# A change to a kernel

A Trainium2 kernel in Tile. Each change is traced through the code before it is run; then its result is given, and at the end why.

## The inputs

From the reference program:

~~~python
D_MODEL = 1024
BATCH = 1
SEQ = 1024
DEPTH = 1
HEAD_DIM = 64
D_ATTN = D_MODEL // 2
D_RWKV = D_MODEL - D_ATTN
D_MIX = D_ATTN + D_RWKV
N_ATTN_HEADS = D_ATTN // HEAD_DIM
N_RWKV_HEADS = D_RWKV // HEAD_DIM
DILATED_BRANCHES = ((128, 1), (512, 4), (2048, 16))
Q_BLOCK = 128
LORA_DECAY = 32
LORA_AAA = 32
LORA_MV = 32
LORA_GATE = 96
D_FF = 4 * D_MODEL
NORM_EPS = 1e-6
GN_EPS = 64e-5
N_SHIFT = 3 * D_RWKV + LORA_DECAY + LORA_AAA + LORA_GATE
N_COLS_FIRST = 3 * D_ATTN + N_SHIFT
N_COLS_REST = N_COLS_FIRST + LORA_MV
kernel_name = "hybrid_dilated_attn_rwkv7_sandwich"
_drawn_inputs = setup_inputs
def setup_inputs(seed: int = 0) -> dict:
    key = jax.random.key(seed)
    ks = iter(jax.random.split(key, 40))
    f32 = jnp.float32
    nrm = lambda shape, scale: jax.random.normal(next(ks), shape, f32) * scale
    gain = lambda shape: 1.0 + nrm(shape, 0.05)
    L1 = DEPTH - 1
    return {
        "x": nrm((BATCH, SEQ, D_MODEL), 1.0),
        "norm_mix_pre": gain((DEPTH, D_MODEL)),
        "norm_mix_post": gain((DEPTH, D_MODEL)),
        "norm_ffn_pre": gain((DEPTH, D_MODEL)),
        "norm_ffn_post": gain((DEPTH, D_MODEL)),
        "w_in_first": nrm((D_MODEL, N_COLS_FIRST), D_MODEL ** -0.5),
        "w_in_rest": nrm((L1, D_MODEL, N_COLS_REST), D_MODEL ** -0.5),
        "mu_shift": jax.random.uniform(next(ks), (DEPTH, N_SHIFT), f32),
        "mu_shift_mv": jax.random.uniform(next(ks), (L1, LORA_MV), f32),
        "attn_out_gain": gain((DEPTH, D_ATTN)),
        "decay_w0": jax.random.uniform(next(ks), (DEPTH, D_RWKV), f32, -5.0, 0.0),
        "decay_up": nrm((DEPTH, LORA_DECAY, D_RWKV), 0.5 * LORA_DECAY ** -0.5),
        "aaa_a0": nrm((DEPTH, D_RWKV), 0.1),
        "aaa_up": nrm((DEPTH, LORA_AAA, D_RWKV), 0.5 * LORA_AAA ** -0.5),
        "mv_v0": nrm((L1, D_RWKV), 0.5),
        "mv_up": nrm((L1, LORA_MV, D_RWKV), 0.5 * LORA_MV ** -0.5),
        "gate_up": nrm((DEPTH, LORA_GATE, D_RWKV), LORA_GATE ** -0.5),
        "k_k": 0.85 + nrm((DEPTH, D_RWKV), 0.1),
        "k_a": 1.0 + nrm((DEPTH, D_RWKV), 0.1),
        "r_k": nrm((DEPTH, N_RWKV_HEADS, HEAD_DIM), 0.1),
        "gn_w": gain((DEPTH, D_RWKV)),
        "gn_b": nrm((DEPTH, D_RWKV), 0.02),
        "w_out": nrm((DEPTH, D_MIX, D_MODEL), D_MIX ** -0.5),
        "w_ffn_up": nrm((DEPTH, D_MODEL, D_FF), D_MODEL ** -0.5),
        "w_ffn_down": nrm((DEPTH, D_FF, D_MODEL), D_FF ** -0.5),
    }
def setup_inputs(seed=0):
    import zlib
    import numpy as np
    out = dict(_drawn_inputs(seed))
    spreads = {}
    factors = {'decay_up': 5.252, 'aaa_a0': 3.836, 'gn_w': 3.302, 'gn_b': 8.0}
    for name, (base, spread) in spreads.items():
        noise = np.random.default_rng([zlib.crc32(name.encode()), seed]).standard_normal(out[name].shape)
        drawn = base * np.exp(spread * noise) if base else spread * noise
        out[name] = __import__('jax').numpy.asarray(drawn.astype(out[name].dtype))
    for name, factor in factors.items():
        out[name] = (out[name] * factor).astype(out[name].dtype)
    return out
~~~

## The kernel

This version passes the check below. Parts that the changes do not touch are left out, as marked.

~~~python
import math
import numpy as np
import concourse.bass as bass
import concourse.tile as tile
from concourse import mybir
F32 = mybir.dt.float32
F32R = mybir.dt.float32r
I32 = mybir.dt.int32
AF = mybir.ActivationFunctionType
OP = mybir.AluOpType
AX = mybir.AxisListType
PSUM = bass.MemoryType.PSUM
DRAM = bass.MemoryType.DRAM
P = 128
S = 1024
D = 1024
KB = D // P
# ... lines 18 to 26 left out
WAIT = {'mrg1.0': 26.0, 'mrg1.3': 4.0, 'mrg2.0': 15.5, 'mrg3.0': 19.5, 'vo3_1': 10.5, 'pre1.0': 9.5, 'e0': 14.5, 'mrg0.0': 29.5, 'vo0_1': 18.5, 'pre3.0': 7.0, 'ab0': 13, 'ab1': 5.0, 'norm3': 3, 'norm2': 3.5, 'vo1_0': 6, 'pre0.0': 6.5, 'vo0_0': 13.0, 'mrg1.2': 5.0, 'vo2_1': 9.5, 'pre2.0': 9.0, 'vo1_1': 6.5, 'vo2_0': 8.0, 'vo3_0': 12.0, 'mrg3.1': 3.5, 'e2': 1, 'c2.2': 1, 'pre1.3': 4, 'T4': 1, 'mrg3.3': 1, 'e4': 1.0, 'VU3': 5.5, 'c3.1': 4.0, 'c6.2': 1.5, 'EO1_1': 1, 'PE4': 5.0, 'e1.0': 2.5, 'e5': 2.5, 'pre2': 0, 'EO0_1': 2, 'e6.0': 0, 'VU7': 1.5, 'ab0.0': 1.5, 'T5': 1, 'e7': 6, 'VU1': 5, 'ab5.0': 4, 'e6': 1.0, 'c4.0': 1, 'EO4_0': 11.0, 'e5.0': 0, 'ab2.0': 2.5, 'c1.1': 2.0, 'e3': 1.5, 'EO5_1': 5, 'VU4': 7.5, 'c1.2': 1, 'ab4': 0, 'e7.0': 2.5, 'EO5_0': 2.5, 'c5.2': 1, 'c2.1': 2.5, 'T1': 5, 'ab3': 0, 'pre1': 0, 'pre2.1': 0, 'mrg2.2': 4, 'c0': 4, 'EO2_1': 3, 'e1': 0}
PRI = (300, 600, 3500, 2500)
# ... lines 29 to 31 left out
def hybrid_kernel(tc, x, par, cst, strip, win, wup_lora, gup, gnwb, grow, wout, wup, wdown, out, dbg=None):
    nc = tc.nc
    PE, V, A, G = nc.tensor, nc.vector, nc.scalar, nc.gpsimd
    dbg = dbg or {}
    def mm(o, lhsT, rhs, start=True, stop=True):
        return PE.matmul(o, lhsT, rhs, start=start, stop=stop, skip_group_check=True)
    def mm3(o, lh, ll, rh, rl, start, stop):
        mm(o, lh, rh, start, False)
        mm(o, ll, rh, False, False)
        mm(o, lh, rl, False, stop)
    with (
        tc.tile_pool(name="const", bufs=1) as cp,
        tc.tile_pool(name="stage", bufs=2) as stg,
        tc.tile_pool(name="small", bufs=2) as sm,
        tc.tile_pool(name="psum", bufs=2, space=PSUM) as ps,
        tc.tile_pool(name="dram", bufs=1, space=DRAM) as dp,
        tc.tile_pool(name="top", bufs=1, side="right") as tp,
    ):
# ... lines 50 to 54 left out
        ident = c[:, CC_ID:CC_ID + 128]
        bone = c[:, CC_BONE:CC_BONE + 2]
        mask = c[:, CC_MASK:CC_MASK + 128].rearrange("p (a t) -> p a t", a=2)
        def rsqrt(y, xin, n, nm, tg=""):
# ... lines 59 to 77 left out
            V.tensor_tensor(m, m, v_, OP.mult)
            V.scalar_tensor_tensor(y, m, 1.5, y, OP.add, OP.mult)
        r_d = dp.tile([S, 512], F32, name="r_d")
        a_d = dp.tile([P, 4, S], F32, name="a_d")
        rd_d = dp.tile([4, 4, 2, 2, P], F32, name="rd_d")
        g_d = dp.tile([S, 512], F32, name="g_d")
        x_d = dp.tile([S, D], F32, name="x_d")
        u_d = [dp.tile([P, 16 * 512], F32, name=f"u_d{i}") for i in range(7)]
        t_d = dp.tile([2, 512, S], F32, name="t_d")
# ... lines 87 to 92 stand in the diff
        z_d = [dp.tile([32, 4160], F32, name=f"z_d{i}") for i in range(2)]
        zp_d = dp.tile([8, 64, 2, 4, 2, 64], F32, name="zp_d")
        left = tc.tile_pool(name="hT", bufs=1)
        hpool = left.__enter__()
# ... lines 97 to 103 stand in the diff
            raw = stg.tile([P, KB, P], F32, name=f"wr_{nm}", tag="wr", bufs=3)
            E.dma_start(raw, src)
            hi = stg.tile([P, KB, P], F32R, name=f"wh_{nm}", tag="wh")
            lo = stg.tile([P, KB, P], F32R, name=f"wl_{nm}", tag="wl")
            A.activation(hi, raw, AF.Copy)
            return raw, hi, lo
        wslab = lambda i: win[i].rearrange("p (k m) -> p k m", k=KB)
        def proj_mm(nm, hf, hi, lo):
            pz = ps.tile([P, 512], F32, name=f"z_{nm}_{hf}", tag="z")
            ts = slice(hf * 512, hf * 512 + 512)
# ... lines 114 to 116 left out
        def proj(nm, blk, evac):
            raw, hi, lo = load_w(wslab(blk), nm)
# ... lines 119 to 126 left out
        with tc.tile_pool(name="xin", bufs=1, side="right") as xp:
# ... lines 128 to 133 left out
            def stat_x(u):
                for t in (2 * u, 2 * u + 1):
                    sq = xp.tile([P, D], mybir.dt.bfloat16, name=f"xsq{t}", tag="sq")
# ... lines 137 to 140 left out
            def turn_x(u):
                tt = slice(u * 256, u * 256 + 256)
                for q in range(4):
                    tag = "wwabcyww"[4 * (u % 2) + q]
                    pt = ps.tile([P, 2, 256], F32, name=f"xT{u}_{q}", tag=tag, bufs=2 if tag == "w" else 1)
# ... lines 146 to 178 left out
            def low2(hf):
                pz = ps.tile([P, 512], F32, name=f"z_L2_{hf}", tag="z")
                ts = slice(hf * 512, hf * 512 + 512)
# ... lines 182 to 225 left out
            th = l0.tile([32, S], F32, name="th")
# ... lines 227 to 255 left out
        def lora():
# ... lines 257 to 269 left out
            for b in range(4):
                for q, T_ in ((0, TW), (1, TA)):
# ... lines 272 to 280 left out
                        tl2 = cm
                    out_.append((t_d[q, b * P:(b + 1) * P, :], tl2))
                    if len(out_) > 1:
                        nc.sync.dma_start(*out_.pop(0))
                    yield 0.5, 1.5
            yield 0.0, 3.0
            nc.sync.dma_start(*out_.pop(0))
        def gate():
            for t in range(8):
# ... lines 290 to 296 stand in the diff
        def d_full(d, h):
            v = d[h * 16:h * 16 + 16]
            return bass.AP(tensor=v.tensor, offset=v.offset, ap=[[64, 64], [4160, 16], [1, 64]])
        def d_blk(d):
            v = d[0:32]
            return bass.AP(tensor=v.tensor, offset=v.offset, ap=[[1040, P], [64, 16], [1, 16]])
        R = {}
        own = (slice(0, 64), slice(64, 128))
        lo, hi = own
# ... lines 306 to 308 left out
        def t5(name, tag, bufs=1):
            return R["p"].tile([P, 512], F32, name=name, tag=tag, bufs=bufs)
        def bank(name, tag, shape=(P, 8, 64), bufs=1):
            return ps.tile(list(shape), F32, name=name, tag=tag, bufs=bufs)
        def norms(p):
            pst = bank(f"pst{p}", "a", (P, 512))
            for f in range(2):
                k_ = KR[4 + p, f]
                sq = t5(f"sq{p}_{f}", "Rt", 2)
# ... lines 318 to 331 left out
        def pre_pair(p):
            col = lambda base: pr[:, base + p:base + p + 1]
            PcL, BON, n2, T = R["PcL"], R["BON"], N2.pop(p), IN.pop(p)
# ... lines 335 to 422 left out
        def merge(p):
            N, zd = Ns.pop(p), z_d[p % 2]
            t16 = lambda nm, tag, bufs=1: R["p"].tile([P, 16, 64], F32, name=f"{nm}{p}", tag=tag, bufs=bufs)
            Z, X, W = t16("Z", "Z"), t16("X", "VU"), t16("W", "Zq", 2)
# ... lines 427 to 530 left out
        def unit_c(n):
            T1, T2 = st.pop(n)
            HV = HVs[n]
            Y = Ys[n] = t5(f"Y{n}", "Y", 2)
            for c_ in range(2):
# ... lines 536 to 545 left out
                VU = VUs[n]
# ... lines 547 to 550 left out
                if n < 7 or c_ == 0:
                    dst = HV[lo, 1] if c_ == 0 else HVs[n + 1][lo, 0]
# ... lines 553 to 556 left out
        def unit_g(n):
            if n == 0:
                R["gwb"] = [R["p"].tile([P, 512], F32, name=f"gw{q}", tag=f"gw{q}") for q in range(2)]
                for q in range(2):
                    nc.sync.dma_start(R["gwb"][q], gnwb[q:q + 1, :].to_broadcast([P, 512]))
            ts = slice(n * P, (n + 1) * P)
# ... lines 563 to 566 left out
            Y = Ys.pop(n)
            ysq = t5(f"ysq{n}", "ysq")
            A.activation(ysq, Y, AF.Square)
            vr = sm.tile([P, 8], F32, name=f"vr{n}", tag="vr")
            rs = sm.tile([P, 8], F32, name=f"rs{n}", tag="rs")
            V.tensor_reduce(vr, c8(ysq), axis=AX.X, op=OP.add)
            V.tensor_scalar(vr, vr, 1.0 / DH, GN_EPS, op0=OP.mult, op1=OP.add)
            rsqrt(rs, vr, 8, f"gn{n}", "g")
            V.tensor_tensor(c8(bv), c8(bv), bc(R["BON"][:, n].rearrange("p q h -> p (q h)"), 64), OP.mult)
            V.tensor_tensor(bv, bv, R["gwb"][1], OP.add)
            V.tensor_tensor(c8(Y), c8(Y), bc(rs, 64), OP.mult)
# ... lines 578 to 585 stand in the diff
            pv = bank(f"pv{p}_{hf}", "y")
            for t in range(4):
                PE.transpose(fl(pv[:, 2 * t:2 * t + 2]), zt_[:, t * P:(t + 1) * P], ident)
# ... lines 589 to 596 stand in the diff
            for d, src in ((v_d, vt), (vc_d, vc)):
                nc.sync.dma_start(d[hf * 512:hf * 512 + 512, p * P:(p + 1) * P].rearrange("(t q) m -> q t m", q=P),
                                  src.rearrange("p (t m) -> p t m", t=4))
            yield 0.0, 2.5
# ... lines 601 to 606 stand in the diff
                        last[0] = sm.tile([P, 1], F32, name=f"car_{nm}", tag="carry")
                    shift_evac(zt_, pz, hf, pr[:, PC_MU + i:PC_MU + i + 1], mu1[:, i:i + 1], last[0])
                else:
                    A.activation(zt_, pz, AF.Copy)
                if i < 8:
                    KR[i, hf] = zt_
# ... lines 613 to 619 stand in the diff
                j = next((j for j, t in enumerate(todo) if t[3] is None or t[3] in done), None)
                if j is None:
                    return None
                u = todo.pop(j)
                raw, hi_, lo_ = load_w(wslab(2 + u[1]), u[0], A)
                for q in (slice(0, 4), slice(4, 8)):
                    V.tensor_tensor(lo_[:, q], raw[:, q], hi_[:, q].bitcast(F32), OP.subtract)
                return u, hi_, lo_
            nxt = None
            while todo or nxt:
                nxt = nxt or pick()
                if not nxt:
                    yield None
                    continue
                (nm, i, shift, _), hi_, lo_ = nxt
                nxt = pick()
                ev = proj_spill(nm, i, shift)
                for hf in range(2):
                    pz = ps.tile([P, 512], F32, name=f"z_{nm}_{hf}", tag="z")
                    ts = slice(hf * 512, hf * 512 + 512)
                    for k in range(KB):
                        mm3(pz, hi_[:, k, :], lo_[:, k, :], hT[:, 0, k, ts], hT[:, 1, k, ts], k == 0, k == KB - 1)
# ... lines 642 to 651 stand in the diff
                    if all(x[0] in done for x in map(pre, j[2])):
                        jobs.remove(j)
                        live.append([max([done[x] + d for x, d in map(pre, j[2])] + [0.0]) + WAIT.get(j[0], j[3]), j, None, 0, ()])
                live.sort(key=lambda e: order[e[1][0]])
                for e in live:
                    if e[0] <= now and all(x in done and done[x] + d <= now for x, d in e[4]):
                        if e[2] is None:
                            e[2] = e[1][1]()
                        with tc.high_priority(offset=e[1][4]):
                            got = next(e[2], None)
                        if got is None:
                            done[e[1][0]] = now
                            live.remove(e)
                        else:
                            now += got[0]
                            e[0] = now + WAIT.get(f"{e[1][0]}.{e[3]}", got[1])
                            e[3] += 1
                            if len(got) > 2 and got[2]:
                                done[got[2]] = now
# ... lines 671 to 684 stand in the diff
            R["ctx"] = tc.tile_pool(name="rwkv", bufs=1, side="right")
            R["p"] = R["ctx"].__enter__()
            R["PcL"] = R["p"].tile([64, 16, 4, 2], F32, name="PcL")
            R["BON"] = R["p"].tile([P, 8, 4, 2], F32, name="BON")
            yield 0.0, 0.0
        def open_tr():
            R["TR"] = [trp.tile([P, 2, 4, 2, 2, 64], F32, name=f"TR{i}", tag=f"TR{i}") for i in range(2)]
            for i in range(2):
                G.memset(R["TR"][i][hi].rearrange("p c q h s m -> p (c q h) s m")[:, :, 1, :], 0.0)
            yield 0.0, 0.0
        todo = [(f"{n}{p}", 4 * j + p, True, need if p > 1 else None) for p in range(4)
# ... lines 696 to 699 left out
        jobs = [("lora", lora, [], 8.0, 0), ("open", open_units, ["lora"], 0.0, 0)]
# ... lines 701 to 711 left out
        jobs.append(("tr", open_tr, ["gate"], 0.0, 0))
        vos = [f"vo{p}_{hf}" for p in range(4) for hf in range(2)]
        for n in range(8):
            jobs.append((f"ld{n + 4}", lambda n=n: unit_ld(n), {0: ["pre3", "tr"], 1: ["P0"], 2: ["mrg3"], 3: ["P1"]}.get(n, [f"P{n - 2}"]), 0.0 if n else 3.0, PRI[1]))
            jobs.append((f"zl{n}", lambda n=n: unit_zl(n), [f"e{n - 2}"] if n > 1 else ["mrg3"], 0.0 if n > 1 else 3.0, PRI[1]))
            jobs.append((f"hv{n}", lambda n=n: unit_hv(n), vos + ([f"C{n - 2}"] if n > 1 else ["pre3"]), 1.0, PRI[2]))
            jobs.append((f"vu{n}", lambda n=n: unit_vu(n), vos + ([f"C{n - 2}"] if n > 1 else ["mrg3"]), 1.0, PRI[2]))
            jobs.append((f"ab{n}", lambda n=n: unit_ab(n, st), [f"ld{n + 4}"] + ([f"C{n - 2}"] if n > 1 else []), 0.0, PRI[1]))
            jobs.append((f"e{n}", lambda n=n: unit_e(n, st), [(f"h{n}", 1.0), f"zl{n}"] + ([f"e{n - 1}"] if n else []), 0.0, PRI[1]))
# ... lines 721 to 729 stand in the diff
        w2_ctx = tc.tile_pool(name="w2", bufs=4, side="right")
        w2p = w2_ctx.__enter__()
        at_ctx = tc.tile_pool(name="attn", bufs=2, side="right")
# ... lines 733 to 820 stand in the diff
            nc.sync.dma_start(raw, wout[k * P:(k + 1) * P, :])
            w = WO[k] = pool.tile([P, 2, D], F32R, name=f"WO{k}", tag=tag, bufs=4)
            if k < 4:
                ga = pr[:, PC_GATT + k:PC_GATT + k + 1]
                A.activation(w[:, 0], raw, AF.Copy, scale=ga)
                V.scalar_tensor_tensor(w[:, 1], raw, ga, w[:, 0].bitcast(F32), OP.mult, OP.subtract)
# ... lines 827 to 861 stand in the diff
            mx = stg.tile([P, 2, 4, P], F32R, name=f"mxr{t}", tag="wh")
            A.activation(mx[:, 0], pt, AF.Copy)
            V.tensor_tensor(mx[:, 1], pt, mx[:, 0].bitcast(F32), OP.subtract)
            return mx
        def half_a(t):
            m = mp.tile([P, 4, P], F32, name=f"ma{t}", tag="ma")
            nc.sync.dma_start(m, a_d[:, :, (t ^ 1) * P:(t ^ 1) * P + P])
            mx = stg.tile([P, 2, 4, P], F32R, name=f"mxa{t}", tag="wl")
            A.activation(mx[:, 0], m, AF.Copy)
            V.tensor_tensor(mx[:, 1], m, mx[:, 0].bitcast(F32), OP.subtract)
            return mx
        def half_mm(t, pm, mx, k0, first, last):
            for n in range(2):
                ns = slice(n * 512, n * 512 + 512)
                for k in range(4):
                    w = WO[k0 + k]
                    mm3(pm[n], mx[:, 0, k], mx[:, 1, k], w[:, 0, ns], w[:, 1, ns], first and k == 0, last and k == 3)
        def mix_x1(t, pm, y=None):
            tt = slice(t * P, (t + 1) * P)
            xt = stg.tile([P, D], F32, name=f"xr{t}", tag="wr", bufs=3)
            nc.sync.dma_start(xt, x[tt, :])
            st = sm.tile([P, 8], F32, name=f"st{t}", tag="st", bufs=4)
# ... lines 884 to 890 stand in the diff
                for n in range(2):
                    V.scalar_tensor_tensor(src[n], pm[n], sa[:, 1, t:t + 1], src[n], OP.mult, OP.add)
            for n in range(2):
                A.activation(jm, src[n], AF.Square, accum_out=st[:, 2 + n:3 + n])
            V.tensor_tensor(st[:, 2:3], st[:, 2:3], st[:, 3:4], OP.add)
            if joint:
                V.tensor_tensor(st[:, 2:3], st[:, 2:3], sa[:, 3, t:t + 1], OP.mult)
            rstd1(st[:, 4:5], st[:, 2:3], f"m{t}")
            if joint:
                V.tensor_tensor(st[:, 4:5], st[:, 4:5], sa[:, 1, t:t + 1], OP.mult)
            for n in range(2):
                ns = slice(n * 512, n * 512 + 512)
# ... lines 903 to 912 left out
        def mix_h2(t, yg, between=None):
            h = t // 4
            qs = slice((t % 4) * P, (t % 4 + 1) * P)
            f = lambda z: z[:, :, qs]
            pt = []
            for q in range(2):
                pt.append(ps.tile([P, 4, P], F32, name=f"h2t{t}_{q}", tag="cy"[q], bufs=1))
# ... lines 920 to 923 left out
            if h == 0:
                for q in range(2):
                    last = V.tensor_tensor(HB[q, 0][:, 1, :, qs], pt[q], HB[q, 0].bitcast(F32)[:, 0, :, qs], OP.subtract)
                return last
            B11, B21 = HB[0, 0].bitcast(F32), HB[1, 0].bitcast(F32)
            V.tensor_tensor(f(T1), pt[0], B11[:, 0, :, qs], OP.subtract)
            V.tensor_tensor(f(T1), f(T1), B11[:, 1, :, qs], OP.subtract)
            V.tensor_tensor(f(T2), pt[1], f(T1), OP.subtract)
            if between:
                between()
            V.tensor_tensor(HB[1, 1][:, 1, :, qs], pt[1], HB[1, 1].bitcast(F32)[:, 0, :, qs], OP.subtract)
            V.tensor_tensor(f(T3), f(T2), B11[:, 0, :, qs], OP.subtract)
            V.tensor_tensor(f(T3), f(T3), B11[:, 1, :, qs], OP.subtract)
            V.tensor_tensor(f(T4), B21[:, 0, :, qs], f(T2), OP.subtract)
# ... lines 938 to 952 stand in the diff
        V.tensor_reduce(sa[:, 0, :], pq, axis=AX.X, op=OP.add)
        V.tensor_scalar(sa[:, 0, :], sa[:, 0, :], 1.0 / 512, NORM_EPS, op0=OP.mult, op1=OP.add)
        rsqrt(sa[:, 1, :], sa[:, 0, :], 8, "a", "wa")
        V.tensor_tensor(sa[:, 2, :], sa[:, 0, :], sa[:, 1, :], OP.mult)
        V.tensor_tensor(sa[:, 3, :], sa[:, 1, :], sa[:, 1, :], OP.mult)
        at_ctx.__exit__(None, None, None)
        if "A" in dbg:
            nc.sync.dma_start(dbg["A"], a_d)
        h2_ctx = tc.tile_pool(name="h2", bufs=1, side="right")
        h2p = h2_ctx.__enter__()
        HB = {(q, h): h2p.tile([P, 2, 4, 512], F32R, name=f"HB{q}{h}") for q, h in ((0, 0), (1, 0), (1, 1))}
        T2, T1, T3, T4 = (h2p.tile([P, 4, 512], F32, name=f"T{k}", tag="T", bufs=5) for k in (2, 1, 3, 4))
        ygs = {}
        ax = {0: half_a(ORD[0])}
        pms[0] = pm_new(ORD[0], "ww")
        pms[1] = pm_new(ORD[1], "bc")
        pe_order = tc.manual_schedule(engines={mybir.EngineType.PE})
# ... lines 970 to 987 left out
        def bank(nm, tag):
            return ps.tile([P, 512], F32, name=nm, tag=tag, bufs=2 if tag in "zw" else 1)
        def split_w(raw, nm, E=V, pool=None):
            w = (pool or w2p).tile([P, 2, D], F32R, name=f"wo{nm}", tag="w2" if pool is None else "wx", bufs=4 if pool is None else 3)
# ... lines 992 to 995 left out
        def up_raw(cb, nm):
            raw = stg.tile([P, D], F32, name=f"wr_up{nm}", tag="wr", bufs=3)
# ... lines 998 to 1000 left out
            s21 = stg.tile([P, D], F32, name=f"s21_{j}", tag="wh")
# ... lines 1002 to 1028 left out
        TS = {k: [t] for k, t in ((2, T2), (1, T1), (3, T3), (4, T4))}
        early_, late = slice(0, 384), slice(384, 512)
        for k, v in TS.items():
            v.append(tp.tile([P, 4, 512], F32R, name=f"T{k}h", tag="woA", bufs=4))
            A.activation(v[1][:, :, early_], v[0][:, :, early_], AF.Copy)
        def t_low(k, qs, E):
            raw, hi, lo = TS[k]
            E.tensor_tensor(lo[:, :, qs], raw[:, :, qs], hi.bitcast(F32)[:, :, qs], OP.subtract)
        new_low = lambda k: TS[k].append(h2p.tile([P, 4, 512], F32R, name=f"T{k}l", tag="T", bufs=5))
# ... lines 1038 to 1041 left out
        raw = up_raw(4, "e2")
        W1[2] = [stg.tile([P, D], F32R, name=f"w12{q}", tag=("wh", "wl")[q]) for q in range(2)]
        A.activation(W1[2][0], raw, AF.Copy)
        V.tensor_tensor(W1[2][1], raw, W1[2][0].bitcast(F32), OP.subtract)
        def t2_late():
            A.activation(TS[2][1][:, :, late], T2[:, :, late], AF.Copy)
            t_low(2, late, V)
        mix_h2(ORD[7], ygs.pop(7), t2_late)
        up_first(2, W1[2])
        for k in (1, 3, 4):
            A.activation(TS[k][1][:, :, late], TS[k][0][:, :, late], AF.Copy)
            new_low(k)
# ... lines 1054 to 1059 stand in the diff
            def evac(nm, src, add=None):
                u = fp.tile([P, 512], F32, name=f"u{nm}", tag="uq", bufs=8)
                r = fp.tile([P, 512], F32, name=f"r{nm}", tag="r", bufs=2)
                if add is not None:
                    V.tensor_tensor(u, src, add, OP.add)
                    src = u
                A.activation(r, src, AF.Relu)
                V.scalar_tensor_tensor(u, src, 0.0, r, OP.max, OP.mult)
                return u
            def keep(nm, src):
# ... lines 1070 to 1077 left out
            def up_last(j, ws, c11):
                X = XB[j]
                s2, s1, s3, s4, a22 = ws
                prod(X, s2, HT[2], False)
                Z = bank(f"Z{j}", ZT[j % 2])
# ... lines 1083 to 1092 left out
                S = [fp.tile([P, 512], F32, name=f"S{k}_{j}", tag="uq", bufs=8) for k in (1, 2, 3, 4)]
# ... lines 1094 to 1122 left out
        with tc.tile_pool(name="ffd", bufs=1) as fp:
# ... lines 1124 to 1161 left out
                ur = stg.tile([P, D], F32, name=f"ur{i}_{g}", tag="wr", bufs=3)
# ... lines 1163 to 1276 left out
def kernel(**inputs):
# ... lines 1278 to 1282 left out
    for name in _INS:
        a = np.ascontiguousarray(t[name])
        arrays[f"in_{name}_dram"] = a
        args.append(nc.dram_tensor(f"in_{name}_dram", a.shape, mybir.dt.from_np(a.dtype), kind="ExternalInput").ap())
    args.append(nc.dram_tensor("out_0_dram", (S, D), F32, kind="ExternalOutput").ap())
# ... lines 1288 to 1291 left out
~~~

## The check

Each version is built for the chip and then run in the instruction-level simulator with its race detector on. The run must end, and the outputs must be finite and agree with the reference within bounds. A version can fail by a data race, a semaphore race, a deadlock, NaN or inf, wrong values, a read of memory that it has not written, or a refusal by the build. The simulator fills memory that was never written with NaN and refuses most reads of bytes that still belong to an earlier tile. Tile gives a tile its slot at its first write; tiles of one tag take their slots in the order in which the code first writes them, while other ready work may be reordered; a deadlock over slots is found when the kernel is built.

## Change 1, to the kernel above

~~~diff
--- before.py
+++ after.py
@@ -87,6 +87,7 @@
         zs_d = dp.tile([24, P, S], F32, name="zs_d")
         ar_d = dp.tile([8, P, 2, 4, P], F32, name="ar_d")
         bk_d = dp.tile([8, P, 2, 4, P], F32, name="bk_d")
+        qk_d = dp.tile([8, 2, P, S], F32, name="qk_d")
         v_d = dp.tile([S, 512], F32, name="v_d")
         vc_d = dp.tile([S, 512], F32, name="vc_d")
         n_d = [dp.tile([32, 4160], F32, name=f"n_d{i}") for i in range(2)]
@@ -97,7 +98,7 @@
         hT = hpool.tile([P, 2, KB, S], F32R, name="hT", tag="big")
         ev_ctx = tc.tile_pool(name="ev", bufs=2)
         evp = ev_ctx.__enter__()
-        evb = [3]
+        evb = [4]
         def gcopy(dst, src):
             G.tensor_scalar(dst, src, 1.0, 0.0, op0=OP.mult, op1=OP.add)
         def load_w(src, nm, E=nc.sync):
@@ -290,7 +291,7 @@
                 pg = ps.tile([P, 512], F32, name=f"g{t}", tag="w")
                 tt = slice(t * P, (t + 1) * P)
                 mm3(pg, sgh[:, tt], sgl[:, tt], gh, gl, True, True)
-                go = evp.tile([P, 512], F32, name=f"go{t}", tag="ev", bufs=3)
+                go = evp.tile([P, 512], F32, name=f"go{t}", tag="ev", bufs=4)
                 A.activation(go, pg, AF.Copy)
                 nc.scalar.dma_start(g_d[t * P:(t + 1) * P, :], go)
                 yield 0.7, 0.7
@@ -578,8 +579,9 @@
             V.tensor_tensor(Y, Y, R["gwb"][0], OP.mult)
             V.tensor_tensor(Y, Y, bv, OP.add)
             V.tensor_tensor(Y, Y, gg, OP.mult)
-            yield 0.0, 11.0
-            nc.sync.dma_start(r_d[ts, :], Y)
+            if n < 6:
+                yield 0.0, 11.0
+            (nc.sync if n < 6 else A).dma_start(r_d[ts, :], Y)
             yield 0.0, 0.0
         def v_out(p, hf):
             zt_ = VZ.pop((p, hf))
@@ -589,8 +591,8 @@
             mv = sm.tile([P, 8], F32, name=f"mv{p}_{hf}", tag="mv")
             V.tensor_reduce(mv, pv, axis=AX.X, op=OP.add)
             V.tensor_scalar(mv, mv, 1.0 / DH, None, op0=OP.mult)
-            vt = evp.tile([P, 512], F32, name=f"vt{p}_{hf}", tag="ev", bufs=3)
-            vc = evp.tile([P, 512], F32, name=f"vc{p}_{hf}", tag="ev", bufs=3)
+            vt = evp.tile([P, 512], F32, name=f"vt{p}_{hf}", tag="ev", bufs=4)
+            vc = evp.tile([P, 512], F32, name=f"vc{p}_{hf}", tag="ev", bufs=4)
             A.activation(c8(vt), pv, AF.Copy)
             V.tensor_tensor(c8(vc), pv, bc(mv, 64), OP.subtract)
             yield 0.5, 3.0
@@ -601,6 +603,15 @@
         def proj_spill(nm, i, shift):
             last = [None]
             def ev(hf, pz):
+                hs_ = slice(hf * 512, hf * 512 + 512)
+                if 12 <= i < 20:
+                    sc = -0.125 if i < 16 else 1.0
+                    zh, zl_ = (evp.tile([P, 512], F32R, name=f"ev{c_}_{nm}_{hf}", tag="ev", bufs=evb[0]) for c_ in "hl")
+                    A.activation(zh, pz, AF.Copy, scale=sc)
+                    V.scalar_tensor_tensor(zl_, pz, sc, zh.bitcast(F32), OP.mult, OP.subtract)
+                    for j, t in enumerate((zh, zl_)):
+                        A.dma_start(qk_d[i - 12, j, :, hs_], t.bitcast(F32))
+                    return
                 zt_ = evp.tile([P, 512], F32, name=f"ev_{nm}_{hf}", tag="ev" if i >= 8 else "kr", bufs=evb[0] if i >= 8 else 8)
                 if shift:
                     if hf == 0:
@@ -613,7 +624,7 @@
                 elif i < 12:
                     VZ[i - 8, hf] = zt_
                 else:
-                    A.dma_start(zs_d[i, :, hf * 512:hf * 512 + 512], zt_)
+                    A.dma_start(zs_d[i, :, hs_], zt_)
             return ev
         def slabs(todo, done):
             def pick():
@@ -642,10 +653,10 @@
                         if k == KB - 1:
                             ev(hf, pz)
                         yield 0.7, [f"{nm}_{hf}", nm][:1 + hf] if k == KB - 1 else []
-        def drive(todo, jobs):
-            now, done, live = 0.0, {}, []
+        def drive(jobs, z, done):
+            now, live = 0.0, []
             pre = lambda x: x if isinstance(x, tuple) else (x, 0.0)
-            z = slabs(todo, done)
+            order = {j[0]: i for i, j in enumerate(jobs)}
             jobs = list(jobs)
             while jobs or live:
                 for j in list(jobs):
@@ -671,14 +682,15 @@
                             e[4] = got[3] if len(got) > 3 else ()
                         break
                 else:
-                    step = next(z, None)
-                    if step is None:
+                    step = next(z, "end")
+                    if step == "end" and "z" not in done:
+                        done["z"] = now
+                    elif step in ("end", None):
                         now = min(max([e[0]] + [done[x] + d for x, d in e[4]]) for e in live if all(x in done for x, d in e[4]))
                     else:
                         now += step[0]
                         for nm in step[1]:
                             done[nm] = now
-            return z
         def open_units():
             lp_ctx.__exit__(None, None, None)
             l0_ctx.__exit__(None, None, None)
@@ -721,9 +733,11 @@
             jobs.append((f"c{n}", lambda n=n: unit_c(n), [(f"ab{n}", WAIT.get(f"T{n}", 5.0)), "mrg3", (f"hv{n}", 4.0)] + ([(f"C{n - 1}", WAIT.get(f"H{n}", 1.8))] if n else [])
                          + ([f"g{n - 2}"] if n > 1 else []), 0.0, PRI[2]))
             jobs.append((f"g{n}", lambda n=n: unit_g(n), [f"g{n - 1}", f"c{n - 1}"] if n else ["mrg3"], 0.0, 0))
-        order = {j[0]: i for i, j in enumerate(jobs)}
-        with tc.manual_schedule(engines={mybir.EngineType.PE, mybir.EngineType.SP}):
-            rest = drive(todo, jobs)
+        pe_order = tc.manual_schedule(engines={mybir.EngineType.PE, mybir.EngineType.SP})
+        pe_order.__enter__()
+        done = {}
+        rest = slabs(todo, done)
+        drive(jobs, rest, done)
         R["ctx"].__exit__(None, None, None)
         tr_ctx.__exit__(None, None, None)
         ev_ctx.__exit__(None, None, None)
@@ -733,88 +747,115 @@
         ap_ = evp = at_ctx.__enter__()
         evb[0] = 2
         sa = cp.tile([P, 9, 8], F32, name="sa")[:, 0:4]
-        stripT = ap_.tile([P, S], F32, name="stripT", bufs=1)
-        sqa = ap_.tile([P, S], F32, name="sqa", bufs=1)
-        nc.sync.dma_start(stripT, strip)
-        last_av = [None]
-        def attn_pair(p):
-            Q, K_ = [], []
-            for src, T_, sc in ((12, Q, -0.125), (16, K_, 1.0)):
-                raw = stg.tile([P, S], F32, name=f"{'qk'[src > 12]}r{p}", tag="wr", bufs=3)
-                nc.sync.dma_start(raw, zs_d[src + p])
-                th, tl = (ap_.tile([P, S], F32R, name=f"{'qk'[src > 12]}{c_}{p}", tag=f"{'qk'[src > 12]}{c_}") for c_ in "hl")
-                A.activation(th, raw, AF.Copy, scale=sc)
-                V.scalar_tensor_tensor(tl, raw, sc, th.bitcast(F32), OP.mult, OP.subtract)
-                T_ += [th, tl]
+        aset = {q: ap_ for q in (0, 2)}
+        at, sx, ptt, pot = {}, {}, {}, {}
+        def at_load(p):
+            at[p] = []
+            for h in range(2):
+                t3 = [aset[p].tile([P, S], F32R, name=f"{nm}{p}_{h}", tag=f"{nm}{h}", bufs=1) for nm in ("qs", "kh", "kl")]
+                at[p].append(t3)
+                hs_ = slice(64 * h, 64 * h + 64)
+                for d in range(2):
+                    nc.sync.dma_start(t3[0][own[d]].bitcast(F32), qk_d[p, d, hs_, :])
+                for j in range(2):
+                    for d in range(2):
+                        nc.sync.dma_start(t3[1 + j][own[d]].bitcast(F32), qk_d[4 + p, j, hs_, :])
+            if p == 0:
+                nc.sync.dma_start(stripT, strip)
+            yield 0.0, 0.0
+        def at_vt(p):
             vT = stg.tile([P, S], F32, name=f"vT{p}", tag="wr", bufs=3)
             nc.sync.dma_start(vT, zs_d[20 + p])
-            Vt = ap_.tile([P, 8, P], F32, name=f"Vt{p}", tag="Vt", bufs=1)
+            yield 0.0, 4.5
+            Vt = ap_.tile([P, 8, P], F32, name=f"Vt{p}", tag="Vt", bufs=2)
+            at[p, "v"] = Vt
             for q in range(2):
-                pt = ps.tile([P, 4, P], F32, name=f"vt{p}_{q}", tag="yb"[q], bufs=1)
+                pt = ps.tile([P, 4, P], F32, name=f"vt{p}_{q}", tag="z")
                 for t in range(4):
                     PE.transpose(pt[:, t], vT[:, (4 * q + t) * P:(4 * q + t + 1) * P], ident)
                 A.activation(Vt[:, 4 * q:4 * q + 4, :], pt, AF.Copy)
-            def av(g, PTs, rb):
-                po = ps.tile([P, 512], F32, name=f"po{p}_{g}", tag="by"[g % 2], bufs=1)[:, 0:256]
-                for j in [0, 2 * g + 1] + list(range(1, 2 * g + 1)):
-                    n = 128 if j > 2 * g else 256
-                    for h in range(2):
-                        last_av[0] = mm(po[own[h], 0:n], Vt[:, j, h * 64:h * 64 + 64], PTs[h][:, 256 * j:256 * j + n], j == 0, j == 2 * g or g == 0)
-                cols = slice(256 * g, 256 * g + 256)
-                ao = ap_.tile([P, 512], F32, name=f"ao{p}_{g}", tag="ev")[:, 0:256]
-                V.tensor_tensor(ao, po, rb, OP.mult)
-                nc.sync.dma_start(a_d[:, p, cols], ao)
-                if p == 0:
-                    A.activation(sqa[:, cols], ao, AF.Square)
+                yield 0.45, 0.0
+        def at_s(p, i):
+            w, n = P * (i + 1), 8 * p + i
+            nbk = 1 if w <= 512 else 2
+            sx[n] = [ap_.tile([P, S], F32, name=f"S{p}_{i}_{h}", tag="S", bufs=4) for h in range(2)]
+            mn = [sm.tile([P, 2], F32, name=f"mn{p}_{i}_{h}", tag="mn", bufs=4) for h in range(2)]
+            if i % 2 == 0:
+                at[p, "den"] = sm.tile([P, 8, 2], F32, name=f"den{p}_{i // 2}", tag="den")[:, 0:2]
+            den = at[p, "den"]
+            for k in range(nbk):
+                lo_, hi_ = 512 * k, min(w, 512 * k + 512)
+                so = S - w + lo_
+                for h in range(2):
+                    qs, kh, kl = at[p][h]
+                    pS = ps.tile([P, 512], F32, name=f"pS{p}_{i}_{h}_{k}", tag="w")
+                    for q, kk_ in enumerate((kh, kl)):
+                        mm(pS[:, :hi_ - lo_], qs[:, i * P:(i + 1) * P], kk_[:, lo_:hi_], q == 0, q == 1)
+                    V.tensor_tensor_reduce(sx[n][h][:, lo_:hi_], pS[:, :hi_ - lo_], stripT[:, so:so + hi_ - lo_], 1.0,
+                                           3e38 if k == 0 else mn[h][:, 0:1], OP.add, OP.min, accum_out=mn[h][:, k:k + 1])
+                if k < nbk - 1:
+                    yield 0.92, 1.5
+            for h in range(2):
+                A.activation(sx[n][h][:, :w], sx[n][h][:, :w], AF.Exp, scale=-1.0, bias=mn[h][:, nbk - 1:nbk],
+                             accum_out=den[:, h, 1 - i % 2:2 - i % 2])
+            yield 4 * 0.00045 * (hi_ - lo_), 0.0
+        def at_t(p, i):
+            w, n, g = P * (i + 1), 8 * p + i, i // 2
+            nbk = 1 if w <= 512 else 2
+            if i % 2 == 0:
+                ptt[p, g] = [ap_.tile([P, 1920 if g % 2 else 1408], F32, name=f"PT{p}_{g}_{h}", tag=f"PT{g % 2}") for h in range(2)]
+            o = P * (2 * g + 1 - i)
+            for h in range(2):
+                PT = ptt[p, g][h]
+                for k in range(nbk):
+                    nb_ = min(4, i + 1 - 4 * k)
+                    bk_ = k if nbk == 2 else h
+                    pt = ps.tile([P, 4, P], F32, name=f"pT{p}_{i}_{h}_{k}", tag="ac"[bk_], bufs=1)
+                    for j in range(nb_):
+                        PE.transpose(pt[:, j], sx[n][h][:, (4 * k + j) * P:(4 * k + j + 1) * P], ident)
+                    f = (4 * k + nb_ - 1) * 256 + o
+                    dst = PT[:, 4 * k * 256 + o:f + P] if nb_ == 1 else PT.rearrange("p (j c) -> p j c", c=P)[:, (4 * k * 256 + o) // P:f // P + 1:2]
+                    if bk_ == 0:
+                        A.activation(dst, pt[:, 0:nb_], AF.Copy)
+                    else:
+                        V.tensor_copy(dst, pt[:, 0:nb_])
+                if h == 0:
+                    yield 0.105 * (i + 1), max(0.5 + 0.00088 * w, 1.5 if nbk == 2 else 0.0) - 0.105 * (i + 1)
                 else:
-                    sq = ap_.tile([P, 256], F32, name=f"sqa{p}_{g}", tag="sq", bufs=1)
-                    A.activation(sq, ao, AF.Square)
-                    V.tensor_tensor(sqa[:, cols], sqa[:, cols], sq, OP.add)
-            pend = []
-            for g in range(4):
-                PTs = [ap_.tile([P, 1920 if g % 2 else 1408], F32, name=f"PT{p}_{g}_{h}", tag=f"PT{g % 2}") for h in range(2)]
-                den = sm.tile([P, 8, 2], F32, name=f"den{p}_{g}", tag="den")[:, 0:2]
-                for i in (2 * g, 2 * g + 1):
-                    w = P * (i + 1)
-                    nbk = 1 if w <= 512 else 2
-                    Sx = [ap_.tile([P, 512 * nbk], F32, name=f"S{p}_{i}_{h}", tag=f"S{nbk}") for h in range(2)]
-                    mn = [sm.tile([P, 2], F32, name=f"mn{p}_{i}_{h}", tag="mn", bufs=4) for h in range(2)]
-                    for k in range(nbk):
-                        lo_, hi_ = 512 * k, min(w, 512 * k + 512)
-                        so = S - w + lo_
-                        pS = [ps.tile([P, 512], F32, name=f"pS{p}_{i}_{h}_{k}", tag="w") for h in range(2)]
-                        for q, (a_, b_) in enumerate(((1, 0), (0, 0), (0, 1))):
-                            for h in range(2):
-                                mm(pS[h][:, :hi_ - lo_], Q[a_][own[h], i * P:(i + 1) * P], K_[b_][own[h], lo_:hi_], q == 0, q == 2)
-                        for h in range(2):
-                            V.tensor_tensor_reduce(Sx[h][:, lo_:hi_], pS[h][:, :hi_ - lo_], stripT[:, so:so + hi_ - lo_], 1.0,
-                                                   3e38 if k == 0 else mn[h][:, 0:1], OP.add, OP.min,
-                                                   accum_out=mn[h][:, k:k + 1])
-                    for h in range(2):
-                        A.activation(Sx[h][:, :w], Sx[h][:, :w], AF.Exp, scale=-1.0, bias=mn[h][:, nbk - 1:nbk],
-                                     accum_out=den[:, h, 1 - i % 2:2 - i % 2])
-                        o = P * (2 * g + 1 - i)
-                        for k in range(nbk):
-                            nb_ = min(4, i + 1 - 4 * k)
-                            pt = ps.tile([P, 4, P], F32, name=f"pT{p}_{i}_{h}_{k}", tag="ac"[k], bufs=1)
-                            for j in range(nb_):
-                                PE.transpose(pt[:, j], Sx[h][:, (4 * k + j) * P:(4 * k + j + 1) * P], ident)
-                            f = (4 * k + nb_ - 1) * 256 + o
-                            dst = PTs[h][:, 4 * k * 256 + o:f + P] if nb_ == 1 else PTs[h].rearrange("p (j c) -> p j c", c=P)[:, (4 * k * 256 + o) // P:f // P + 1:2]
-                            if k == 0 and (h == 0 or nbk == 2):
-                                A.activation(dst, pt[:, 0:nb_], AF.Copy)
-                            else:
-                                V.tensor_copy(dst, pt[:, 0:nb_])
-                    if i % 2 == 0 and pend:
-                        av(*pend.pop(0))
-                rden = sm.tile([P, 8, 2], F32, name=f"rden{p}_{g}", tag="rden")[:, 0:2]
-                V.reciprocal(rden, den)
-                nc.sync.dma_start(rd_d[p, g].rearrange("h s q -> q h s"), rden)
-                rb = ap_.tile([P, 256], F32, name=f"rb{p}_{g}", tag="rb", bufs=1)
+                    yield 0.105 * (i + 1), 0.0
+            del sx[n]
+        def at_r(p, g):
+            rden = sm.tile([P, 8, 2], F32, name=f"rden{p}_{g}", tag="rden")[:, 0:2]
+            V.reciprocal(rden, at[p, "den"])
+            nc.sync.dma_start(rd_d[p, g].rearrange("h s q -> q h s"), rden)
+            yield 0.0, 3.0, None, ((f"V{4 * p + g - 1}", 0.0),) if p or g else ()
+            rb = at[p, "rb", g] = ap_.tile([P, 256], F32, name=f"rb{p}_{g}", tag="rb", bufs=1)
+            for h in range(2):
+                nc.sync.dma_start(rb[own[h]], rd_d[p, g, h:h + 1].rearrange("o s q -> o (s q)").to_broadcast([64, 256]))
+            yield 0.0, 0.0
+        def at_v(p, g):
+            Vt, PTs = at[p, "v"], ptt.pop((p, g))
+            po = ps.tile([P, 512], F32, name=f"po{p}_{g}", tag="by"[g % 2], bufs=1)[:, 0:256]
+            js = [0, 2 * g + 1] + list(range(1, 2 * g + 1))
+            for x, j in enumerate(js):
+                n = 128 if j > 2 * g else 256
                 for h in range(2):
-                    nc.sync.dma_start(rb[own[h]], rd_d[p, g, h:h + 1].rearrange("o s q -> o (s q)").to_broadcast([64, 256]))
-                pend.append((g, PTs, rb))
-            av(*pend.pop(0))
+                    mm(po[own[h], 0:n], Vt[:, j, h * 64:h * 64 + 64], PTs[h][:, 256 * j:256 * j + n], j == 0, j == 2 * g or g == 0)
+                if x == 4 and g == 3:
+                    yield 2.1, 0.0
+            yield 0.47 * (2 * g + 1) + 0.25 - (2.1 if g == 3 else 0.0), 0.6, f"v{4 * p + g}", ((f"R{4 * p + g}", 3.5),)
+            cols = slice(256 * g, 256 * g + 256)
+            ao = ap_.tile([P, 512], F32, name=f"ao{p}_{g}", tag="ev")[:, 0:256]
+            V.tensor_tensor(ao, po, at.pop((p, "rb", g)), OP.mult)
+            if p == 0:
+                A.activation(sqa[:, cols], ao, AF.Square)
+            else:
+                sq = ap_.tile([P, 256], F32, name=f"sqa{p}_{g}", tag="sq", bufs=1)
+                A.activation(sq, ao, AF.Square)
+                V.tensor_tensor(sqa[:, cols], sqa[:, cols], sq, OP.add)
+            yield 0.0, 1.0
+            nc.sync.dma_start(a_d[:, p, cols], ao)
+            yield 0.0, 0.0
         WO = {}
         def load_wo(k, pool, tag):
             raw = stg.tile([P, D], F32, name=f"wo{k}", tag="wr", bufs=3)
@@ -827,35 +868,86 @@
             else:
                 A.activation(w[:, 0], raw, AF.Copy)
                 V.tensor_tensor(w[:, 1], raw, w[:, 0].bitcast(F32), OP.subtract)
-        for p in range(3):
-            with tc.high_priority(offset=PRI[3]):
-                attn_pair(p)
-            if p == 0:
-                for _ in rest:
-                    pass
-            else:
-                load_wo(2 + 2 * p, w2p, "w2")
-                load_wo(3 + 2 * p, w2p, "w2")
-        left.__exit__(None, None, None)
+        def wo_job(k):
+            load_wo(k, w2p if k > 3 else M["tp"], "w2" if k > 3 else "woA")
+            yield 0.0, 0.0
+        ORD = [0, 4, 1, 5, 2, 6, 3, 7]
+        M, part = {}, {}
+        def open_left():
+            left.__exit__(None, None, None)
+            for nm, bufs in (("tcomb", 1), ("mixy", 2), ("attn1", 1)):
+                M[nm] = tc.tile_pool(name=nm, bufs=bufs)
+                M[nm + "_p"] = M[nm].__enter__()
+            M["tp"], M["yp"] = M["tcomb_p"], M["mixy_p"]
+            aset[1] = aset[3] = M["attn1_p"]
+            yield 0.0, 0.0
+        def r_ahead(i):
+            t = ORD[i]
+            m = w2p.tile([P, 512], F32, name=f"mr{t}", tag="mr", bufs=1)
+            nc.sync.dma_start(m, r_d[t * P:(t + 1) * P, :])
+            yield 0.0, 4.5
+            pt = ps.tile([P, 4, P], F32, name=f"mxtr{t}", tag="z")
+            for j in range(4):
+                PE.transpose(pt[:, j], m[:, j * P:(j + 1) * P], ident)
+            mx = stg.tile([P, 2, 4, P], F32R, name=f"mxr{t}", tag="wh")
+            A.activation(mx[:, 0], pt, AF.Copy)
+            V.tensor_tensor(mx[:, 1], pt, mx[:, 0].bitcast(F32), OP.subtract)
+            yield 0.45, 2.5
+            y = part[i] = M["yp"].tile([P, D], F32, name=f"y{t}", tag="y")
+            for n in range(2):
+                ns = slice(n * 512, n * 512 + 512)
+                pm = ps.tile([P, 512], F32, name=f"pm{t}_{n}", tag="z")
+                for k in range(4):
+                    w = WO[4 + k]
+                    mm3(pm, mx[:, 0, k], mx[:, 1, k], w[:, 0, ns], w[:, 1, ns], k == 0, k == 3)
+                    if k % 2 == 1:
+                        if k == 3:
+                            A.activation(y[:, ns], pm, AF.Copy)
+                        yield 1.36, 0.0
+        jobs = [("L0", lambda: at_load(0), [], 0.0, PRI[3])]
+        for n in range(32):
+            p, i = n // 8, n % 8
+            w = P * (i + 1)
+            jobs.append((f"S{n}", lambda p=p, i=i: at_s(p, i), [(f"L{p}", WAIT.get(f"L{p}", 6.0) if i == 0 else 0.0)] + ([(f"S{n - 1}", WAIT.get(f"w{n}", 1.7))] if n else [])
+                         + ([f"T{n - 2}"] if n > 1 else []), 0.0, PRI[3]))
+        jobs.append(("left", open_left, ["z"], 0.0, PRI[3]))
+        for n in range(32):
+            p, i, g = n // 8, n % 8, n % 8 // 2
+            w = P * (i + 1)
+            gi = n // 2
+            jobs.append((f"T{n}", lambda p=p, i=i: at_t(p, i), [(f"S{n}", WAIT.get(f"X{n}", 1.9 + 0.00088 * w))] + ([(f"T{n - 1}", WAIT.get(f"t{n}", 0.8))] if n else [])
+                         + ([f"v{gi - 2}"] if gi > 1 else []), 0.0, PRI[3]))
+            if i % 2 == 1:
+                jobs.append((f"R{gi}", lambda p=p, g=g: at_r(p, g), [(f"S{n}", 3.6 + 0.0018 * w)], 0.0, PRI[3]))
+                jobs.append((f"V{gi}", lambda p=p, g=g: at_v(p, g), [(f"T{n}", WAIT.get(f"V{gi}", 1.3)), f"VT{p}"] + ([f"V{gi - 2}"] if gi > 1 else []), 0.0, PRI[3]))
+            if i == 0:
+                jobs.append((f"VT{p}", lambda p=p: at_vt(p), [f"S{max(n - 3, 0)}"] + ([f"v{4 * p - 5}"] if p > 1 else []), 0.0, PRI[3]))
+            if i == 0 and p:
+                jobs.append((f"L{p}", lambda p=p: at_load(p), ["left"] if p == 1 else [f"S{n - 9}"], 0.0, PRI[3]))
+            if n in (8, 10, 12, 14, 20, 22, 24, 26):
+                k = 4 + (n - 8) // 2 if n < 16 else (n - 20) // 2
+                jobs.append((f"wo{k}", lambda k=k: wo_job(k), [f"S{n}"] + (["left"] if k < 4 else []), 0.0, 0))
+        for i in range(2):
+            jobs.append((f"ra{i}", lambda i=i: r_ahead(i), [("wo7", 6.0), ["S18", "ra0"][i]], 0.0, 0))
+        stripT = ap_.tile([P, S], F32, name="stripT", bufs=1)
+        sqa = ap_.tile([P, S], F32, name="sqa", bufs=1)
+        drive(jobs, rest, {})
+        pe_order.__exit__(None, None, None)
+        M["attn1"].__exit__(None, None, None)
         if "R" in dbg:
             nc.sync.dma_start(dbg["R"], r_d)
-        tp_ctx = tc.tile_pool(name="tcomb", bufs=1)
-        tp = tp_ctx.__enter__()
+        tp, tp_ctx = M["tp"], M["tcomb"]
         mix_ctx = tc.tile_pool(name="mix", bufs=2)
         mp = mix_ctx.__enter__()
-        for k in range(4):
-            load_wo(k, tp, "woA")
         gpM = mp.tile([P, D], F32, name="gpM", bufs=1)
         nc.sync.dma_start(gpM, grow[1:2, :].to_broadcast([P, D]))
         gF = mp.tile([P, D], F32, name="gF", bufs=1)
         nc.sync.dma_start(gF, grow[2:3, :].to_broadcast([P, D]))
         BF = mybir.dt.bfloat16
-        ORD = [0, 4, 1, 5, 2, 6, 3, 7]
-        def half_r(t, tag, scaled=True):
+        def half_r(t, tag):
             m = w2p.tile([P, 512], F32, name=f"mr{t}", tag="mr", bufs=1)
             nc.sync.dma_start(m, r_d[t * P:(t + 1) * P, :])
-            if scaled:
-                A.activation(m, m, AF.Copy, scale=sa[:, 2, t:t + 1])
+            A.activation(m, m, AF.Copy, scale=sa[:, 2, t:t + 1])
             pt = ps.tile([P, 4, P], F32, name=f"mxtr{t}", tag=tag, bufs=2 if tag in "zw" else 1)
             for j in range(4):
                 PE.transpose(pt[:, j], m[:, j * P:(j + 1) * P], ident)
@@ -884,7 +976,7 @@
             jm = mp.tile([P, D], BF, name=f"jm{t}", tag="jh", bufs=1)[:, 0:512]
             joint = y is None
             if joint:
-                y = mp.tile([P, D], F32, name=f"y{t}", tag="y")
+                y = M["yp"].tile([P, D], F32, name=f"y{t}", tag="y")
                 src = pm
             else:
                 src = [y[:, n * 512:n * 512 + 512] for n in range(2)]
@@ -938,15 +1030,7 @@
             V.tensor_tensor(f(T4), B21[:, 1, :, qs], f(T4), OP.add)
         def pm_new(t, tags):
             return [ps.tile([P, 512], F32, name=f"pm{t}_{n}", tag=tags[n], bufs=2 if tags[n] in "zw" else 1) for n in range(2)]
-        with tc.high_priority(offset=PRI[3]):
-            attn_pair(3)
-        rx, part, pms = {0: half_r(ORD[0], "z", False), 1: half_r(ORD[1], "z", False)}, {}, {}
-        for i in range(2):
-            pr_ = pm_new(ORD[i], "zz")
-            half_mm(ORD[i], pr_, rx.pop(i), 4, True, True)
-            part[i] = mp.tile([P, D], F32, name=f"y{ORD[i]}", tag="y")
-            for n in range(2):
-                A.activation(part[i][:, n * 512:n * 512 + 512], pr_[n], AF.Copy)
+        rx, pms = {}, {}
         pq = ps.tile([P, 8, 2], F32, name="pq", tag="a", bufs=1)
         for t in range(8):
             mm(pq[:, t ^ 1], sqa[:, t * P:(t + 1) * P], bone)
@@ -1054,6 +1138,7 @@
             t_low(k, slice(0, 512), V)
         HT = {k: v[1:] for k, v in TS.items()}
         mix_ctx.__exit__(None, None, None)
+        M["mixy"].__exit__(None, None, None)
         if "x1" in dbg:
             nc.sync.dma_start(dbg["x1"], x_d)
         with tc.tile_pool(name="ffn", bufs=1) as fp:
~~~

### Trace

1. Hunks in order.
 - `qk_d` [8,2,128,1024] is added in DRAM.
 - `evb` and the "ev" tag go from 3 to 4 bufs.
 - `unit_g`: for n=6,7 the 11.0 yield goes and the store of `r_d` moves to the ACT queue.
 - `proj_spill`: blocks 12..19 are scaled, split into hi/lo and stored to `qk_d`.
 - `drive` takes `z` and `done`, and records "z" when the slabs end.
 - PE/SP manual order now spans both drives.
 - Attention becomes jobs L/S/T/R/V/VT, with wo, left and ra jobs. Pools tcomb, mixy and attn1 open inside a job. The dict `at` carries tiles between jobs.
 - `half_r` loses `scaled`, `y` moves to `mixy`, and `mixy` exits after `mix`.

2. `qk_d` indexing. Writer: `qk_d[i - 12, j, :, hs_]`, i=12..19, so q is 0..3 and k is 4..7. Reader: `qk_d[p, d, hs_, :]` into `own[d]`, and `qk_d[4 + p, j, hs_, :]` into both halves. `qs` stacks q-hi over q-lo for one head. Then `qs.T @ kh` = (qh+ql)·kh and `qs.T @ kl` = (qh+ql)·kl, over 128 rows. That is the old three-term product plus ql·kl, with the same scales -0.125 and 1.0. DMAs go through `.bitcast(F32)` on both sides, so no cast is asked of a hardware queue, which the Trainium skill's DMA page would forbid.

3. Space. Old `attn` pool per partition: strip 4, sqa 4, q/k 32, Vt 4, ev 4, sq 1, S1 4, S2 8, PT 26, rb 1 = 88 KiB. New: 4+4+24+8+4+1+16+26+1 = 88 KiB. Left side: `hT` is 2·8·1024·4 = 64 KiB. After `left` closes: woA 32 + y 8 + attn1 24 = 64 KiB. Exits run attn1, mix, mixy, which is last-in first-out. The "ev" growth in phase one is 2 KiB and that total cannot be formed.

4. PSUM. `pS` uses w(2), `pT` a/c, `po` b/y, and vt/slab/pm z(2): eight banks, unchanged. `bk_` picks "a" for h=0 and "c" for h=1 when one bank suffices. Each is evacuated after its transposes.

5. Slabs across the two drives. `slabs` holds the first `done` while drive two passes `{}`. Formerly the leftover generator ran with the old dict frozen too, so a remaining need already had to be in it. After exhaustion `next(z, "end")` returns "end" again, so the second dict gets "z" and "left" can run. Do L0, L2 and VT1 read slabs not yet traced? L2 waits only on S7. The slab order is in left-out lines, so this stays open and does not carry the verdict.

6. S tiles. Bufs 4, two per n. `S{n}` requires `T{n-2}`, whose transposes are then traced. n=0 and 1 fill four slots, and n=2 reuses the slots of n=0 after T0. Vt has two slots: VT2 waits for v3, the last use of Vt0. L2 reuses pair 0's q/k after S7, and L3 reuses pair 1's after S15. All of these hold.

7. `rb` has one slot: R waits for `V{gi-1}` before allocating, and V waits for R. The chain is acyclic.

8. `den`. Writer in `at_s`: `if i % 2 == 0: at[p, "den"] = sm.tile(...)`, then the Exps fill column `1 - i % 2`. Reader in `at_r`: `V.reciprocal(rden, at[p, "den"])`. The key has p and no g. Can an even `at_s` of the next group run between `S{2g+1}` and `R{g}`?
 Take p=0, g=0, S1 done at t. S2's conditions are (S1, 1.7), T0 and L0. T0 is due at S0+2.01 with two short steps, and ends near t+1. So S2 starts near t+1.7 to t+2.4. R0's condition is (S1, 3.6+0.0018·256), so it starts at t+4.06 at the earliest. If both were ready, `live.sort` by `order` puts every S job before every R job. `WAIT` has no S, R or w key. S2 therefore runs first and rebinds `at[0,"den"]` to `den0_1`, and R0 takes the reciprocal of group 1's tile.

9. Are that tile's bytes written? For R0 it is near a tie. S3 is due at S2+1.7, about t+4.1, and needs T1, which `WAIT['T1']` delays by 1. Either order is possible: finite wrong denominators, or an unwritten column 0.
 Take g=1, S3 done at s. S4 (w=640, two banks) starts at about s+1.7 and binds `den0_2`. It spends 0.92, waits 1.5, does its Exp into column 1 at about s+4.1, and is done at about s+4.35. S5, which fills column 0, needs S4+1.7, at least s+6.05. R1 is due at s+3.6+0.0018·512 = s+4.52. The PE steps in between are under 1 µs (slab 0.7, V0 0.72), so R1 runs before S5. `reciprocal` reads [P,2,2], both columns, while column 0 of `den0_2` has no write before it in the trace. If S4's Exp slipped later, the whole tile would be unwritten.
 The "den" tag has two slots, so `den0_2` sits where `den0_0` was; its column 0 holds an earlier tile's bytes.

10. Middle and last trips. g=2: S6 rebinds before R2 (S5+4.98), and S7 fills column 0 only after about S5+6, the same fault. g=3: the next S belongs to p+1, another key, so R3 reads the right tile. The pattern repeats for each pair.

11. Remaining places. `r_ahead` reads `r_d` through Tile-tracked DRAM. `stripT` and `sqa` are bound before `drive` runs the lambdas. `tp`, `part`, `ORD` and `M` are defined before use. `pe_order` is exited before being rebound.

12. Ranking. The `at[p, "den"]` rebinding is fixed by trace order. R0 would yield wrong but finite or partly unwritten data, and nothing stops the run over finite values. R1 then reads a column that its tile has not written, which the simulator refuses. Wrong values would follow if that read were tolerated. The forecast is a read of unwritten or earlier-tile bytes.

Verdict before the run: it reads memory that it has not written, or goes out of bounds (chance of passing: 6 in 100).

### Result

The version read memory that it had not written, or went out of bounds.

~~~text
RuntimeError: Attempt to read data for sbuf tensor den0_1_5127 (id: 505) accessed memory that's partially uninitialized
~~~

## Trying a fix

Steps 8 and 9 found this fault. The message names den0_1 as partially uninitialized: the reciprocal of R0 reached group 1's tile before S3 had filled its column 0. The shared key `at[p, "den"]` must carry the group as well, at its binding and both its reads.

~~~diff
--- before.py
+++ after.py
@@ -782,6 +782,6 @@
             mn = [sm.tile([P, 2], F32, name=f"mn{p}_{i}_{h}", tag="mn", bufs=4) for h in range(2)]
             if i % 2 == 0:
-                at[p, "den"] = sm.tile([P, 8, 2], F32, name=f"den{p}_{i // 2}", tag="den")[:, 0:2]
-            den = at[p, "den"]
+                at[p, "den", i // 2] = sm.tile([P, 8, 2], F32, name=f"den{p}_{i // 2}", tag="den")[:, 0:2]
+            den = at[p, "den", i // 2]
             for k in range(nbk):
                 lo_, hi_ = 512 * k, min(w, 512 * k + 512)
@@ -827,5 +827,5 @@
         def at_r(p, g):
             rden = sm.tile([P, 8, 2], F32, name=f"rden{p}_{g}", tag="rden")[:, 0:2]
-            V.reciprocal(rden, at[p, "den"])
+            V.reciprocal(rden, at[p, "den", g])
             nc.sync.dma_start(rd_d[p, g].rearrange("h s q -> q h s"), rden)
             yield 0.0, 3.0, None, ((f"V{4 * p + g - 1}", 0.0),) if p or g else ()
~~~

R of a group now reads the tile whose two columns its own two S jobs filled. The job order stays as it was. The new risk is the pair of "den" slots, since each tile lives until its R: R3 is due 5.44 after S7, while S10 starts at 5.79 or later, so two slots suffice. Slab data that L2 or VT1 may read too early could still be hidden, because the slab order is left out. Chance of passing: 82 in 100.

The patched version passed the check.

The run confirms that each reciprocal now finds its own group's sums written, and that two "den" slots suffice in this order; the patched version was not run on a chip. The patch cures the fault by naming the right tile, adds no order and gives up nothing of the change. No other printed key needs mending. The forecast's remark on slab data read too early guessed at left-out lines; the pass bears out no such fault.

## Why change 1 failed

The deciding rule is Python rebinding, which the code shows: a reader that runs as a separate job gets whatever tile the key last named. Tile orders accesses to the tile it is handed and cannot recover the intended one. In the older kernel `den` was local to one g iteration, with its reciprocal after both i. A chip would be harmed too, by the code: group 0 would be normalised with group 1's sums and stale bytes.

The trace in hindsight. The forecast was right about the kind of failure. Step 8 decided it: S2 rebinds the key before R0. Step 9 is false in "`WAIT['T1']` delays by 1": the value is 5, so with S1 done at t, T1 is due at t + 1.9 + 0.23 + 5, about t+7.1, and S3 comes after it. "Near a tie" and "Either order is possible" are then false too, since R0 is due at t+4.06. Step 12 therefore misplaced the refusal at R1, one group too late, though by the same cause. The R1 read was not reached. Step 5 rested on left-out slab lines and step 3 on a total that cannot be formed; the patched version's pass settles both for this check, since it keeps those lines.

To carry over. When a loop body with local tiles is split into jobs that a driver interleaves, check that each dictionary key passing a tile between jobs carries every index by which the tile is renewed, or that the reader runs before the next rebinding. Where only due times decide that, compare them, looking up every delay in the table.
